# A change to a kernel

A Trainium2 kernel in Tile. Each change is traced through the code before it is run; then its result is given, and at the end why.

## The inputs

From the reference program:

~~~python
D_MODEL = 1024
BATCH = 1
SEQ = 512
DEPTH = 2
D_MIX = D_MODEL
D_SGU = D_MIX // 2
SGU_GROUPS = 4
SGU_GROUP_DIM = D_SGU // SGU_GROUPS
CHUNK = 128
D_ATTN = D_MIX - D_SGU
N_HEADS = 4
HEAD_DIM = D_ATTN // N_HEADS // 2
V_HEAD_DIM = 2 * HEAD_DIM
ROT_DIM = HEAD_DIM // 4
ROPE_THETA = 500000.0
Q_BLOCK = 128
D_FF = 2816
CONV_WIDTH = 3
EPS = 1e-6
D_IN = 2 * D_SGU + 3 * D_ATTN
_first_inputs = first_inputs
_narrow_inputs = first_inputs
DEPTH_2 = 1
D_RNN = D_MODEL // 2
RNN_BLOCKS = 8
RNN_BLOCK = D_RNN // RNN_BLOCKS
CONV_WIDTH_2 = 4
LRU_C = 8.0
N_HEADS_2 = 8
HEAD_DIM_2 = 64
N_KV = 2
REP = N_HEADS_2 // N_KV
D_ATT = N_HEADS_2 * HEAD_DIM_2
CMP_LEN = 32
CMP_STRIDE = 16
CMP_HIDDEN = 256
SLC_BLOCK = 64
SLC_TOPK = 16
WINDOW = 512
Q_BLOCK_2 = 64
D_FF_2 = 4 * D_MODEL
NEG = -1e30
FORCED = 1e4
_drawn_inputs = setup_inputs
def setup_inputs(seed=0):
    out = dict(first_inputs(seed))
    for name, value in second_inputs(seed + 1).items():
        if name != "x":
            out[name + "_2"] = value
    return out
def setup_inputs(seed=0):
    import zlib
    import numpy as np
    out = dict(_drawn_inputs(seed))
    spreads = {}
    factors = {'ada_b_2': 4.934,
     'conv_b_2': 7.848,
     'lru_ba_2': 64.0,
     'lru_bx_2': 24.291,
     'cmp_pos_k_2': 8.0,
     'cmp_pos_v_2': 3.628,
     'norm_rnn_out_2': 4.921,
     'norm_att_out_2': 4.714,
     'post_norm_mix_2': 3.405,
     'pre_norm_mlp_2': 3.27,
     'post_norm_mlp_2': 3.619}
    for name, (base, spread) in spreads.items():
        noise = np.random.default_rng([zlib.crc32(name.encode()), seed]).standard_normal(out[name].shape)
        drawn = base * np.exp(spread * noise) if base else spread * noise
        out[name] = __import__('jax').numpy.asarray(drawn.astype(out[name].dtype))
    for name, factor in factors.items():
        out[name] = (out[name] * factor).astype(out[name].dtype)
    return out
~~~

## The kernel

This version passes the check below. Parts that the changes do not touch are left out, as marked.

~~~python
import concourse.bass as bass
import concourse.tile as tile
from concourse import mybir
import numpy as np
F32 = mybir.dt.float32
F32R = mybir.dt.float32r
I32 = mybir.dt.int32
AF = mybir.ActivationFunctionType
ALU = mybir.AluOpType
AX = mybir.AxisListType
PSUM = bass.MemoryType.PSUM
P = 128
S = 512
D = 1024
KD = D // P
NT = S // P
EPS = 1e-6
BIG = 1e30
DEPTH = 2
FF = 2816
NFF = FF // P
GROUPS = ((0, 8), (8, 16), (16, 22))
# ... lines 23 to 25 left out
NCMP = 31
SCALE = 0.125
LAM_INIT = [0.8 - 0.6 * float(np.exp(-0.3 * l)) for l in range(DEPTH)]
SLOPES = [float(np.float32(2.0 ** (-(h + 1)))) for h in range(HEADS2)]
OFFS = (0, 512, 896, 1152)
TRI = 1280
def _fm(w):
    k, m = w.shape
    return w.reshape(k // P, P, m // P, P).transpose(2, 1, 0, 3).reshape(m // P, P, (k // P) * P)
def _tm(w, step):
    k, n = w.shape
    return w.reshape(k // P // step, step, P, n).transpose(0, 2, 1, 3).reshape(k // P // step, P, step * n)
def _cols(v):
    return np.asarray(v).reshape(-1, P).T
# ... lines 40 to 118 left out
STEPS = "a0 k1 a1 k2 a2 k3 a3 v0 v1 b04 n0 u0 u1 u2 u3 s0 s1 s2 s3 y0 y1 y2 y3 y4 y5 y6 y7"
CUT = None
STEPS2 = "b0 q1 w0 b1 q2 w1 p0 h0 c0 h1 c1 x0 x1 h2 c2 l0 q3 x2 h3 c3 p1 l1 x3 g0 l2 h4 c4 g1 l3 h5 c5 g2 g3 h6 c6 o0 n0 h7 c7"
ONE_BANKS = (3, 2, 2, 1)
ONE = dict(X=16, V=8, QK=10, p=8, pt=4, rp=4, OT=4, vt=4, u=4)
_dbg = None
def program(tc, a, at, out):
    nc = tc.nc
    count = [0]
    def dbg(name, ap):
        if _dbg is not None:
            _dbg(nc, name, ap)
    def nm(s):
        count[0] += 1
        return f"{s}_{count[0]}"
    import contextlib
    with contextlib.ExitStack() as ctx:
        const = ctx.enter_context(tc.tile_pool(name="const", bufs=1))
        wp = ctx.enter_context(tc.tile_pool(name="weights", bufs=3))
        scope = {}
        def enter(stack, name, banks, **bufs):
            scope["pool"] = stack.enter_context(tc.tile_pool(name=name, bufs=1, reuse_waits="tile"))
            scope["bufs"] = bufs
            scope["ps"] = stack.enter_context(tc.tile_pool(name="ps_" + name, bufs=1, space=PSUM, reuse_waits="tile"))
            scope["banks"] = dict(zip(("mm", "sc", "tr", "o"), banks))
        def tl(shape, dt, tag, bufs=None):
            return scope["pool"].tile(shape, dt, tag=tag, name=nm(tag), bufs=bufs or scope["bufs"][tag])
        def bank(tag="mm"):
            return scope["ps"].tile([P, 512], F32, tag=tag, name=nm(tag), bufs=scope["banks"][tag])
        def t2(tag, dt=F32R):
            return tl([P, 512], dt, tag)
        def wide(tag, n=512):
            return tl([P, 528], F32, tag)[:, :n]
        def small(n, tag, bufs):
            return tl([P, 16], F32, tag, bufs)[:, :n]
        def sqt():
            return wp.tile([P, 512], F32, tag="sq", name=nm("sq"), bufs=2)
        def ctile(shape, name, dt=F32):
            return const.tile(shape, dt, name=name, tag=name)
        V, A, G, T = nc.vector, nc.scalar, nc.gpsimd, nc.tensor
        def tt(e, o, i0, i1, op):
            e.tensor_tensor(o, i0, i1, op=op)
        def stt(o, i0, s, i1, op0, op1, **kw):
            V.scalar_tensor_tensor(o, i0, s, i1, op0, op1, **kw)
        def gscale(o, i, s, plus=0.0):
            G.tensor_scalar(o, i, s, plus, op0=ALU.mult, op1=ALU.add)
        def fr(ap):
            return ap.bitcast(F32)
        h = ctile([P, KD, S], "h")
        vec = ctile([P, a["vec"].shape[1]], "vec")
        with tc.high_priority():
            nc.sync.dma_start(vec, a["vec"])
            nc.sync.dma_start(h[:, 0, :], a["x"][:, 0, :])
        def col(n, j=0, w=1):
            return vec[:, at[n] + j:at[n] + j + w]
        ident = ctile([P, P], "ident")
        ones = ctile([P, P], "ones")
        G.memset(ones, 1.0)
        G.affine_select(out=ident, in_=ones, pattern=[[1, P]], base=0, channel_multiplier=-1,
                        compare_op=ALU.is_equal, fill=0.0)
        eps = ctile([P, 1], "eps")
        G.memset(eps, EPS)
        AHEAD = 260
        def prep(src, n=1024):
            with tc.high_priority(offset=AHEAD):
                raw = wp.tile([P, 1024], F32, tag="raw", name=nm("raw"), bufs=3)
                nc.sync.dma_start(raw[:, :n], src)
                hi = wp.tile([P, 1024], F32R, tag="whi", name=nm("whi"), bufs=3)
                gscale(hi[:, :n], raw[:, :n], 1.0)
                lo = wp.tile([P, 1024], F32R, tag="wlo", name=nm("wlo"), bufs=3)
                tt(V, lo[:, :n], raw[:, :n], fr(hi[:, :n]), ALU.subtract)
            return hi, lo
        def mm3(o, sh, sl, mh, ml, first, last):
            T.matmul(o, sh, mh, start=first, stop=False)
            T.matmul(o, sh, ml, start=False, stop=False)
            T.matmul(o, sl, mh, start=False, stop=last)
        def fm_k(o, w, X, kk, k, nk):
            c = slice(kk * P, kk * P + P)
            mm3(o, w[0][:, c], w[1][:, c], X[k][0], X[k][1], k == 0, k == nk - 1)
        def fm_group(srcs, X, tags):
            ws = [prep(s) for s in srcs]
            os = [bank(t) for t in tags]
            for k in range(KD):
                for o, w in zip(os, ws):
                    fm_k(o, w, X, k, k, KD)
            return os
        def fm(src, X, tag="mm"):
            return fm_group([src], X, [tag])[0]
        def split_scaled(src, gcol, tag):
            hi, lo = t2(tag), t2(tag)
            A.activation(hi, src, AF.Copy, scale=gcol)
            stt(lo, src, gcol, fr(hi), ALU.mult, ALU.subtract)
            return hi, lo
        def split(src, tag):
            hi, lo = t2(tag), t2(tag)
            A.copy(hi, src)
            tt(V, lo, src, fr(hi), ALU.subtract)
            return hi, lo
        class Sums:
            def __init__(self, total, temp=sqt):
                self.temp = temp
                self.acc = wp.tile([P, 512], F32, tag="acc", name=nm("acc"), bufs=2)
                self.n, self.total = 0, total
            def add(self, src, scale=1.0):
                t = self.acc if self.n == 0 else self.temp()
                A.activation(t, src, AF.Square, scale=scale)
                self.n += 1
                if self.n == self.total:
                    self.last = t
                elif self.n > 1:
                    tt(G, self.acc, self.acc, t, ALU.add)
            def columns(self, o, c):
                for t in range(NT):
                    s = slice(t * P, t * P + P)
                    T.matmul(o[:, c + t:c + t + 1], self.acc[:, s], ones[:, 0:1], start=True, stop=False)
                    T.matmul(o[:, c + t:c + t + 1], self.last[:, s], ones[:, 0:1], start=False, stop=True)
        def rstd_col(o, src, n):
            A.activation(o, src, AF.Sqrt, bias=eps, scale=1.0 / n)
            V.reciprocal(o, o)
        def rstd_newton(o, src, n, tag):
            w = src.shape[-1]
            x, t, y = (small(w, tag, 6) for _ in range(3))
            V.tensor_scalar(x, src, 1.0 / n, EPS, op0=ALU.mult, op1=ALU.add)
            V.tensor_scalar(y.bitcast(I32), x.bitcast(I32), -0.5, 1597463007.0, op0=ALU.mult, op1=ALU.add)
            c = 1.0
            for _ in range(3):
                tt(V, t, y, y, ALU.mult)
                tt(V, t, t, x, ALU.mult)
                stt(y, t, 3.0 / (c * c), y, ALU.subtract, ALU.mult)
                c = -0.5 * c * c * c
            V.tensor_scalar(o, y, c, None, op0=ALU.mult)
        def spread(c, tag, d=None, e=V):
            d = sqt() if d is None else d
            for t in range(NT):
                e.tensor_scalar(d[:, t * P:t * P + P], ident, c[:, t:t + 1], 0.0, op0=ALU.mult, op1=ALU.add)
            o = bank(tag)
            T.matmul(o, ones, d, start=True, stop=True)
            return o
        def norm_row(sums, tag):
            o = bank(tag)
            sums.columns(o, 0)
            c = small(NT, "rc", 3)
            rstd_col(c, o[:, 0:NT], D)
            return c, spread(c, tag)
        def row():
            return tl([P, 512], F32, "R", 2)
        mod = ctile([P, 48], "mod")
        silu_c = ctile([P, KD], "silu_c")
        A.activation(silu_c, col("c", 0, KD), AF.Silu)
        def ada_steps():
            for p in range(12):
                acc = wide("rp")
                for k in range(KD):
                    raw = t2("vt", F32)
# ... lines 273 to 286 left out
        stack = contextlib.ExitStack()
# ... lines 288 to 290 left out
        G.affine_select(out=maskT[:, 384:512], in_=maskT[:, 384:512], pattern=[[-1, P]], base=0, channel_multiplier=1,
                        compare_op=ALU.is_ge, fill=BIG)
# ... lines 293 to 314 left out
        def rows(tag="p"):
            x, y, z = (wide(tag) for _ in range(3))
            return [y[:, 384:512], z[:, 0:256], y[:, 0:384], x]
        def stacked(dst, top, bottom):
            nc.sync.dma_start(fr(dst[0:64]), fr(top))
            nc.sync.dma_start(fr(dst[64:128]), fr(bottom))
        def softmax(qs, ks, half, bias, p, mn, Z, z0):
            r = slice(64 * half, 64 * half + 64)
            for i in (3, 2, 1, 0):
# ... lines 324 to 331 left out
        def transposed(p, j):
            o = bank("tr")
            n = 512 - P * j
            for i in range(j, NT):
                T.transpose(o[:, (i - j) * P:(i - j + 1) * P], p[i][:, j * P:j * P + P], ident)
            hi, lo = t2("pt")[:, :n], t2("pt")[:, :n]
            A.copy(hi, o[:, :n])
            tt(V, lo, o[:, :n], fr(hi), ALU.subtract)
            return hi, lo
        def mixer(l, X, sums, on_h):
            li = LAM_INIT[l]
            CR, SR = tl([P, 512], F32, "CR", 1), tl([P, 512], F32, "SR", 1)
# ... lines 344 to 362 left out
            def rope(o):
                raw, sh = wide("rp"), wide("rp")
                A.copy(raw, o)
                V.stream_shuffle(sh, raw, shuf)
                tt(V, raw, o, CR, ALU.mult)
                tt(G, sh, sh, SR, ALU.mult)
                tt(G, raw, raw, sh, ALU.add)
                return raw
            def q_of(o):
                r = rope(o)
                hi, lo = t2("rp"), t2("rp")
                A.activation(hi, r, AF.Copy, scale=-SCALE)
                stt(lo, r, -SCALE, fr(hi), ALU.mult, ALU.subtract)
                qs = [t2("QK"), t2("QK")]
                stacked(qs[0], hi[0:64], lo[0:64])
                stacked(qs[1], lo[64:128], hi[64:128])
                return qs
            def k_of(o):
                r = rope(o)
                hi, lo = t2("rp"), t2("QK")
                A.copy(hi, r)
                tt(V, lo, r, fr(hi), ALU.subtract)
                ks = [t2("QK"), t2("QK")]
                for m in range(2):
                    x = hi[64 * m:64 * m + 64]
                    stacked(ks[m], x, x)
                return [(k, lo) for k in ks]
            def qk(hd):
                return q_of(fm(a[f"w_q{l}"][hd], X)), k_of(fm(a[f"w_k{l}"][hd], X))
            OT, Y = [], [None] * 8
            SL = small(16, "SL", 1)
            def attend(hd, qs, ks):
                mn, Z, c = (small(8, "sa", 6) for _ in range(3))
                p1 = rows()
# ... lines 397 to 418 left out
            def subln(h0, h1):
                c = SL[:, 4 * h0:4 * h1]
                rstd_newton(c, c, P, "nw")
                for hd in range(h0, h1):
                    tt(V, OT[hd], OT[hd], spread(SL[:, 4 * hd:4 * hd + 4], "o", t2("pt", F32), G), ALU.mult)
# ... lines 424 to 426 left out
            R = row()
# ... lines 428 to 440 left out
            VA = []
# ... lines 442 to 446 left out
            VT = []
# ... lines 448 to 475 left out
            U = {}
            def gate_u(g):
                o = fm(a[f"w_u{l}"][g], X)
                U[g] = t2("u", F32)
                tt(V, U[g], o, R, ALU.mult)
                A.activation(U[g], U[g], AF.Gelu_apprx_tanh)
            def sgu(g):
                x = bank()
                d = slice(g * P, g * P + P)
                for c in range(NT):
                    T.matmul(x[:, c * P:c * P + P], VT[c][:, d], ws[:, d], start=True, stop=True)
                y = wide("rp")
                b = bs[:, d].unsqueeze(1).to_broadcast([P, 4, P])
                stt(y.rearrange("p (c q) -> p c q", c=4), x.rearrange("p (c q) -> p c q", c=4), col(f"sgu_norm{l}", g),
                    b, ALU.mult, ALU.add)
                tt(G, U[g], y, U[g], ALU.mult)
            QK = {0: qks}
# ... lines 493 to 516 left out
        HID = ["V"] * 4 + ["QK"] * 5 + ["OT"] * 2 + ["u"] * 2
        def ffn(l, X, sums, on_h):
            R = row()
            hid = {}
            def conv(o, j):
                t = wide("p", 514)
                G.memset(t[:, 0:2], 0.0)
                tt(V, t[:, 2:514], o, R, ALU.mult)
                y = wide("p")
                A.activation(y, t[:, 0:512], AF.Identity, bias=col(f"cb{l}", j), scale=col(f"cw{l}0", j))
                stt(y, t[:, 1:513], col(f"cw{l}1", j), y, ALU.mult, ALU.add)
                stt(y, t[:, 2:514], col(f"cw{l}2", j), y, ALU.mult, ALU.add)
                return y
            def finish(j, og, ov):
                g = conv(og, j)
                A.activation(g, g, AF.Silu)
                v = conv(ov, NFF + j)
                tt(G, g, g, v, ALU.mult)
                hid[j] = split(g, HID[j % len(HID)])
            def up(j, then=None):
                os = fm_group([a[f"w_{n}{l}"][j] for n in "gv"], X, [("mm", "sc", "tr")[j % 3]] * 2)
                if then:
                    then()
                finish(j, *os)
            def down(g0, g1, last):
                n = g1 - g0
                for m in range(KD):
                    w = prep(a[f"w_d{l}"][m][:, g0 * P:g1 * P], n * P)
                    o = bank(("mm", "sc", "tr")[m % 3])
                    for k in range(n):
                        c = slice(k * P, k * P + P)
                        mm3(o, w[0][:, c], w[1][:, c], hid[g0 + k][0], hid[g0 + k][1], k == 0, k == n - 1)
                    tt(V, h[:, m, :], o, h[:, m, :], ALU.add)
                    if last:
                        on_h(m)
            def stats():
                _, Rp = norm_row(sums, "o")
                A.copy(R, Rp)
            for j in range(22):
                up(j, stats if j == 0 else None)
                for _ in range(2 if j > 18 else 1 if j else 0):
                    next(ada_it, None)
                if j == 9:
                    down(*GROUPS[0], False)
                if j == 17:
                    down(*GROUPS[1], False)
            down(*GROUPS[2], True)
        class Next:
            def __init__(self, gain):
                self.gain, self.X, self.sums = gain, {}, Sums(KD)
            def __call__(self, m):
                self.X[m] = split_scaled(h[:, m, :], col(self.gain, m), "X")
                self.sums.add(h[:, m, :])
        nx = Next("attn_norm0")
        for m in range(KD):
            if m > 0:
                nc.sync.dma_start(h[:, m, :], a["x"][:, m, :])
            nx(m)
        fin = [None, None]
        def last(m):
            if m == 0:
                fin[0], fin[1] = Sums(KD), Sums(KD)
            fin[0].add(h[:, m, :])
            fin[1].add(h[:, m, :], col("final_norm", m))
        if CUT == "two":
            G.memset(mod, 0.1)
            for m in range(KD):
                last(m)
        for l in range(DEPTH if CUT != "two" else 0):
            n2 = Next(f"ffn_norm{l}")
            mixer(l, nx.X, nx.sums, n2)
            if CUT == "mixer":
                dump = n2.X[7][1]
                nc.sync.dma_start(out[:, 0, :], fr(dump))
                stack.close()
                return
            nx = Next(f"attn_norm{l + 1}") if l + 1 < DEPTH else None
            ffn(l, n2.X, n2.sums, nx or last)
        stack.close()
        dbg("h1", h)
        stack = contextlib.ExitStack()
        enter(stack, "two", (2, 2, 2, 2), X=16, K=6, qt=2, VV=4, QS=8, PC=2, ATT=4, RNN=4, XR=5, p=6, pt=4, lr=6, bi=1, cp=1)
        def modulated(T8, gains, shift, temp):
            X = []
            for k in range(KD):
                t = temp()
                stt(t, h[:, k, :], gains[:, k:k + 1], T8, ALU.mult, ALU.mult)
                hi, lo = t2("X"), t2("X")
                A.activation(hi, t, AF.Identity, bias=shift[:, k:k + 1])
                stt(lo, t, shift[:, k:k + 1], fr(hi), ALU.add, ALU.subtract)
                X.append((hi, lo))
            return X
        G1 = ctile([P, KD], "G1")
        stt(G1, mod[:, 8:16], 1.0, col("pre_norm_mix", 0, KD), ALU.add, ALU.mult)
        tt(V, G1, G1, col("final_norm", 0, KD), ALU.mult)
        o = bank("tr")
        fin[0].columns(o, 0)
        fin[1].columns(o, 4)
        c12 = ctile([P, 16], "c12")
        rstd_col(c12[:, 0:4], o[:, 0:4], D)
        tt(V, c12[:, 8:12], c12[:, 0:4], c12[:, 0:4], ALU.mult)
        tt(V, c12[:, 8:12], o[:, 4:8], c12[:, 8:12], ALU.mult)
        rstd_col(c12[:, 4:8], c12[:, 8:12], D)
        tt(V, c12[:, 12:16], c12[:, 0:4], c12[:, 4:8], ALU.mult)
        X = modulated(spread(c12[:, 12:16], "tr"), G1, mod[:, 0:8], lambda: wide("lr"))
        base = tl([P, 512], F32, "base", 1)
        G.iota(base, pattern=[[-1, 512]], base=384, channel_multiplier=1, allow_small_or_imprecise_dtypes=True)
        G.affine_select(out=base, in_=base, pattern=[[-1, 512]], base=384, channel_multiplier=1,
                        compare_op=ALU.is_ge, fill=256 * BIG)
        def distances(g):
            b = t2("cp", F32)
            G.iota(b, pattern=[[128, 4], [0, 4], [-16, 32]], base=-31, channel_multiplier=1,
                   allow_small_or_imprecise_dtypes=True)
            bv = b.rearrange("p (i h n) -> p i h n", i=4, h=4)
            for z in range(4):
                gscale(bv[:, :, z, :], bv[:, :, z, :], SLOPES[4 * g + z])
            G.affine_select(out=b, in_=b, pattern=[[128, 4], [0, 4], [-16, 32]], base=-31, channel_multiplier=1,
                            compare_op=ALU.is_ge, fill=BIG)
            return b
        valid = ctile([P, 1], "valid")
        G.affine_select(out=valid, in_=ones[:, 0:1], pattern=[[0, 1]], base=-31, channel_multiplier=1,
                        compare_op=ALU.is_ge, fill=0.0)
# ... lines 639 to 658 left out
        def gelu(x, t):
            A.activation(t, x, AF.Square)
            V.tensor_scalar(t, t, 0.044715, 1.0, op0=ALU.mult, op1=ALU.add)
            tt(V, t, t, x, ALU.mult)
            A.activation(t, t, AF.Tanh, scale=float(np.sqrt(2.0 / np.pi)))
            V.tensor_scalar(t, t, 0.5, 0.5, op0=ALU.mult, op1=ALU.add)
            tt(V, x, x, t, ALU.mult)
        def compress(n, xs):
# ... lines 667 to 702 left out
            for g in range(2):
                o = bank()
                for z in range(2):
                    m, c = slice((2 * z + g) * P, (2 * z + g) * P + P), slice(z * P, z * P + 64)
                    mm3(o[:, 0:64], hh[:, m], hl[:, m], w[0][:, c], w[1][:, c], z == 0, z == 1)
                v = tl([P, 128], F32R, "vc", 2)
                A.copy(v[:, 0:64], o[:, 0:64])
                tt(V, v[:, 64:128], o[:, 0:64], fr(v[:, 0:64]), ALU.subtract)
                vc.append(v)
            return vc
        def keys(src):
            o = fm(a[src][0], X)
            hi, lo = t2("qt"), t2("K")
            A.copy(hi, o)
            tt(V, lo, o, fr(hi), ALU.subtract)
            out = []
            for g in range(2):
                k = t2("K")
                x = hi[64 * g:64 * g + 64]
                stacked(k, x, x)
                out.append((k, lo))
            return out
        QS = {}
        def queries(m):
            o = fm(a["w_q2"][m], X)
            hi, lo = t2("qt"), t2("qt")
            A.activation(hi, o, AF.Copy, scale=-SCALE)
            stt(lo, o, -SCALE, fr(hi), ALU.mult, ALU.subtract)
            for z in range(2):
                q = t2("QS")
                x = [w[64 * z:64 * z + 64] for w in ((hi, lo) if m < 2 else (lo, hi))]
                stacked(q, *x)
                QS[2 * m + z] = q
        PC = {}
        def compressed(g, KC):
            o = bank("sc")
            for i in range(NT):
                for z in range(4):
                    c = (4 * i + z) * 32
# ... lines 742 to 761 left out
        ATT = [None] * 4
        asum = Sums(4, lambda: t2("pt", F32))
        OUT = {}
        def bias_of(hd):
            b = t2("bi", F32)
            gscale(b, base, SLOPES[hd])
            return b
        def unit(hd, b, bias, tag="p"):
            g = hd // 4
            mn, Z = (small(4, "sa", 8) for _ in range(2))
# ... lines 772 to 786 left out
        def combine(hd):
            g, z = hd // 4, hd % 4
            o = OUT.pop(hd)
            r = slice(32 * z, 32 * z + 32)
            T.matmul(o, CK[1][g][r, :], PC[g][0][r, :], start=False, stop=False)
            T.matmul(o, CK[1][g][r, :], PC[g][1][r, :], start=False, stop=True)
            if hd % 2 == 0:
                ATT[hd // 2] = t2("ATT", F32)
            t = t2("pt", F32)
            A.copy(t[0:64], o[64:128])
            s = 64 * (hd % 2)
            tt(V, ATT[hd // 2][s:s + 64], o[0:64], t[0:64], ALU.add)
            if hd % 2 == 1:
                asum.add(ATT[hd // 2])
        sp = tl([P, 32], F32, "sp", 1)
        lam = col("lru_lambda", 0, 4)
        y, x1, x2, ng = sp[:, 0:4], sp[:, 4:8], sp[:, 8:12], sp[:, 12:16]
        V.tensor_scalar(ng, lam, -1.0, None, op0=ALU.mult)
        tt(V, y, lam, ng, ALU.min)
        A.activation(y, y, AF.Exp)
        V.tensor_scalar(x1, y, 2.0, None, op0=ALU.add)
        V.reciprocal(x1, x1)
        tt(V, y, y, x1, ALU.mult)
        tt(V, x1, y, y, ALU.mult)
# ... lines 811 to 815 left out
        V.tensor_scalar(x2, x2, 2.0, None, op0=ALU.mult)
        stt(x2, ng, 0.0, x2, ALU.max, ALU.add)
        sp8, nsp8 = sp[:, 16:20], sp[:, 20:24]
        V.tensor_scalar(sp8, x2, 8.0, None, op0=ALU.mult)
        V.tensor_scalar(nsp8, x2, -8.0, None, op0=ALU.mult)
        RNN, XR = {}, {}
        rsum = Sums(4)
        sp4, nsp4 = sp[:, 24:28], sp[:, 28:32]
        V.tensor_scalar(sp4, sp8, 0.5, None, op0=ALU.mult)
# ... lines 825 to 828 left out
        def gate_rnn(m):
            o = fm(a["w_gr"][m], X)
            RNN[m] = t2("RNN", F32)
            A.copy(RNN[m], o)
        def lru_in(m):
            o = fm(a["w_xr"][m], X)
            t = wide("lr", 516)
            G.memset(t[:, 0:3], 0.0)
            A.copy(t[:, 3:515], o)
            y = t2("XR", F32)
            A.activation(y, t[:, 0:512], AF.Identity, bias=col("conv_b", m), scale=col("conv_w0", m))
            for j in range(1, 4):
                stt(y, t[:, j:j + 512], col(f"conv_w{j}", m), y, ALU.mult, ALU.add)
            XR[m] = y
        def lru_gates(m):
# ... lines 844 to 858 left out
            A.activation(gt[0], aa, AF.Square)
            stt(q, gt[0], 1.0, q, ALU.add, ALU.mult)
            stt(y, gt[1], 1.0, y, ALU.add, ALU.mult)
            A.activation(q, q, AF.Sqrt, scale=0.25)
            tt(G, y, y, q, ALU.mult)
            s = t2("XR", F32)
            V.tensor_tensor_scan(s, aa, y, 0.0, ALU.mult, ALU.add)
            XR[m] = s
        def lru_out():
            for m in range(4):
                A.activation(RNN[m], RNN[m], AF.Gelu_apprx_tanh)
            for m in range(4):
                tt(G, RNN[m], XR[m], RNN[m], ALU.mult)
                rsum.add(RNN[m])
        Y = [None] * 8
        def half_norm(sums, tiles, gain, k0):
            o = bank()
            sums.columns(o, 0)
            c = small(4, "rc", 3)
            rstd_newton(c, o[:, 0:4], 512, "nw")
            R = spread(c, "mm")
            for m in range(4):
                tt(V, tiles[m], tiles[m], R, ALU.mult)
                Y[k0 + m] = split_scaled(tiles[m], col(gain, m), "X")
        KS = [keys("w_ks")]
        queries(0)
        KS.append(keys("w_kw"))
        gates = ctile([P, NT, 24], "gates")
        VV = []
        os = [bank(t) for t in ("mm", "o", "mm", "o")]
        for c in range(4):
            w = prep(a["w_vv"][c], 560)
            for kk in range(2):
                k = 2 * c + kk
                n = slice(280 * kk, 280 * kk + 280)
                for t in range(NT):
                    tok = slice(t * P, t * P + P)
                    mm3(os[t][:, 0:280], X[k][0][:, tok], X[k][1][:, tok], w[0][:, n], w[1][:, n], k == 0, k == KD - 1)
# ... lines 897 to 904 left out
        V.tensor_scalar(gates, gates, 0.5, 0.5, op0=ALU.mult, op1=ALU.add)
        def head(hd):
            bias = bias_of(hd)
            unit(hd, 0, bias)
            unit(hd, 1, bias)
        CK = {}
        def do2(step):
# ... lines 912 to 930 left out
            elif c == "o":
                lru_out()
            elif c == "n":
                half_norm(rsum, RNN, "norm_rnn_out", 0)
        for step in STEPS2.split():
            do2(step)
        for m in range(4):
            dbg(f"rnn{m}", RNN[m])
            dbg(f"nsa{m}", ATT[m])
        half_norm(asum, ATT, "norm_att_out", 4)
        R1 = spread(c12[:, 0:4], "o")
        for k in range(KD):
            stt(h[:, k, :], h[:, k, :], col("final_norm", k), R1, ALU.mult, ALU.mult)
        ysum = Sums(KD)
        YO = []
        w = [[], []]
        for m0, tags in ((0, ("mm", "mm", "mm", "sc")), (4, ("mm", "sc", "mm", "mm"))):
            os = [bank(t) for t in tags]
            for z, n in enumerate("ra"):
                ws = [prep(a[f"w_o2{n}"][m0 // 2 + i]) for i in range(2)]
                for m in range(4):
                    for k in range(4):
                        c = slice((m % 2) * 512 + k * P, (m % 2) * 512 + k * P + P)
                        mm3(os[m], ws[m // 2][0][:, c], ws[m // 2][1][:, c], *Y[4 * z + k], z + k == 0, z + k == 4)
            for o in os:
                y = t2("QS", F32)
                A.copy(y, o)
                ysum.add(y)
                YO.append(y)
        gp = ctile([P, 3 * KD], "gp")
        stt(gp[:, 0:8], mod[:, 16:24], 1.0, col("post_norm_mix", 0, KD), ALU.add, ALU.mult)
        stt(gp[:, 8:16], mod[:, 40:48], 1.0, col("post_norm_mlp", 0, KD), ALU.add, ALU.mult)
        stt(gp[:, 16:24], mod[:, 32:40], 1.0, col("pre_norm_mlp", 0, KD), ALU.add, ALU.mult)
        def residual(ys, sums, g, each, temp):
            _, R = norm_row(sums, "tr")
            for m in range(KD):
                t = temp()
                stt(t, ys[m], g[:, m:m + 1], R, ALU.mult, ALU.mult)
                tt(V, h[:, m, :], h[:, m, :], t, ALU.add)
                each(m)
        xsum = Sums(KD)
        residual(YO, ysum, gp[:, 0:8], lambda m: xsum.add(h[:, m, :]), lambda: wide("lr"))
        dbg("x3", h)
        stack.close()
        stack = contextlib.ExitStack()
        enter(stack, "mlp", (3, 2, 2, 1), X=16, H=36, y2=8, t=6)
        _, T8 = norm_row(xsum, "tr")
        X = modulated(T8, gp[:, 16:24], mod[:, 24:32], lambda: t2("t", F32))
        hid = {}
        def ff1(j):
            o = fm(a["w_f1"][j], X, ("mm", "sc", "tr")[j % 3])
            r = t2("t", F32)
            A.activation(r, o, AF.Relu)
            q = t2("t", F32)
            tt(G, q, r, r, ALU.mult)
            hid[j] = split(q, "H")
        y2 = [t2("y2", F32) for _ in range(KD)]
        fsum = Sums(KD)
        def ff2(g0, g1):
            for m in range(KD):
                w = prep(a["w_f2"][m][:, g0 * P:g1 * P])
                o = bank(("mm", "sc", "tr")[m % 3])
                for k in range(8):
                    c = slice(k * P, k * P + P)
                    mm3(o, w[0][:, c], w[1][:, c], hid[g0 + k][0], hid[g0 + k][1], k == 0, k == 7)
                if g0 == 0:
                    A.copy(y2[m], o)
                else:
                    tt(V, y2[m], o, y2[m], ALU.add)
                if g1 == 32:
                    fsum.add(y2[m])
        if CUT == "two":
            for j in range(3):
                ff1(j)
            nc.sync.dma_start(out[:, 0, :], fr(hid[2][1]))
            stack.close()
            return
        for j in range(10):
            ff1(j)
        for g in range(4):
            ff2(8 * g, 8 * g + 8)
            for j in range(8 * g + 10, min(8 * g + 18, 32)):
                ff1(j)
        def store(m):
            nc.sync.dma_start(out[:, m, :], h[:, m, :])
        residual(y2, fsum, gp[:, 8:16], store, lambda: t2("t", F32))
        stack.close()
def kernel(**inputs):
    import concourse.bacc as _bacc
    from concourse.bass_utils import run_bass_kernel_spmd as _run
    arrays, at = _layout(inputs)
    nc = _bacc.Bacc("TRN2", target_bir_lowering=False, num_devices=1)
    a, ins = {}, {}
    for n, v in arrays.items():
        ins[f"in_{n}_dram"] = v
        a[n] = nc.dram_tensor(f"in_{n}_dram", v.shape, mybir.dt.from_np(v.dtype), kind="ExternalInput").ap()
    out = nc.dram_tensor("out_0_dram", (P, KD, S), F32, kind="ExternalOutput").ap()
    with tile.TileContext(nc, schedule_with_timeline_sim=True) as tc:
        program(tc, a, at, out)
    r = _run(nc, [ins], core_ids=[0])
    got = r.results[0]["out_0_dram"]
    return got.transpose(2, 1, 0).reshape(1, S, D)
~~~

## The check

Each version is built for the chip and then run in the instruction-level simulator with its race detector on. The run must end, and the outputs must be finite and agree with the reference within bounds. A version can fail by a data race, a semaphore race, a deadlock, NaN or inf, wrong values, a read of memory that it has not written, or a refusal by the build. The simulator fills memory that was never written with NaN and refuses most reads of bytes that still belong to an earlier tile. Tile gives a tile its slot at its first write; tiles of one tag take their slots in the order in which the code first writes them, while other ready work may be reordered; a deadlock over slots is found when the kernel is built.

## Change 1, to the kernel above

~~~diff
--- before.py
+++ after.py
@@ -179,6 +179,7 @@
         eps = ctile([P, 1], "eps")
         G.memset(eps, EPS)
         AHEAD = 260
+        HALVES = slice(0, 256), slice(256, 512)
         def prep(src, n=1024):
             with tc.high_priority(offset=AHEAD):
                 raw = wp.tile([P, 1024], F32, tag="raw", name=nm("raw"), bufs=3)
@@ -215,23 +216,29 @@
             tt(V, lo, src, fr(hi), ALU.subtract)
             return hi, lo
         class Sums:
-            def __init__(self, total, temp=sqt):
-                self.temp = temp
-                self.acc = wp.tile([P, 512], F32, tag="acc", name=nm("acc"), bufs=2)
-                self.n, self.total = 0, total
-            def add(self, src, scale=1.0):
-                t = self.acc if self.n == 0 else self.temp()
-                A.activation(t, src, AF.Square, scale=scale)
-                self.n += 1
-                if self.n == self.total:
-                    self.last = t
-                elif self.n > 1:
+            def __init__(self, total, temp=sqt, acc=None, extra=None, apart=1):
+                self.temp, self.extra, self.apart, self.total = temp, extra or temp, apart, total
+                self.acc = acc() if acc else wp.tile([P, 512], F32, tag="acc", name=nm("acc"), bufs=2)
+                self.n, self.parts, self.cur = 0, [self.acc], None
+            def add(self, write, ts=slice(0, 512)):
+                if ts.start == 0:
+                    self.n += 1
+                    apart = self.n > self.total - self.apart
+                    t = self.acc if self.n == 1 else (self.extra if apart else self.temp)()
+                    if apart:
+                        self.parts.append(t)
+                else:
+                    t = self.parts[self.n - self.total + self.apart]
+                write(t[:, ts])
+                if 1 < self.n <= self.total - self.apart:
                     tt(G, self.acc, self.acc, t, ALU.add)
-            def columns(self, o, c):
-                for t in range(NT):
-                    s = slice(t * P, t * P + P)
-                    T.matmul(o[:, c + t:c + t + 1], self.acc[:, s], ones[:, 0:1], start=True, stop=False)
-                    T.matmul(o[:, c + t:c + t + 1], self.last[:, s], ones[:, 0:1], start=False, stop=True)
+            def square(self, src, scale=1.0, ts=slice(0, 512)):
+                self.add(lambda t: A.activation(t, src, AF.Square, scale=scale), ts)
+        def columns(o, groups, tiles=range(NT)):
+            todo = [(p, c + n, t) for i in range(max(len(q.parts) for q, _ in groups)) for q, c in groups
+                    for p in q.parts[i:i + 1] for n, t in enumerate(tiles)]
+            for i, (p, c, t) in enumerate(todo):
+                T.matmul(o[:, c:c + 1], p[:, t * P:t * P + P], ones[:, 0:1], start=i == 0, stop=i == len(todo) - 1)
         def rstd_col(o, src, n):
             A.activation(o, src, AF.Sqrt, bias=eps, scale=1.0 / n)
             V.reciprocal(o, o)
@@ -247,16 +254,17 @@
                 stt(y, t, 3.0 / (c * c), y, ALU.subtract, ALU.mult)
                 c = -0.5 * c * c * c
             V.tensor_scalar(o, y, c, None, op0=ALU.mult)
-        def spread(c, tag, d=None, e=V):
+        def spread(c, tag, d=None, e=V, o=None):
             d = sqt() if d is None else d
-            for t in range(NT):
+            n = c.shape[-1]
+            for t in range(n):
                 e.tensor_scalar(d[:, t * P:t * P + P], ident, c[:, t:t + 1], 0.0, op0=ALU.mult, op1=ALU.add)
-            o = bank(tag)
-            T.matmul(o, ones, d, start=True, stop=True)
+            o = bank(tag)[:, 0:n * P] if o is None else o
+            T.matmul(o, ones, d[:, 0:n * P], start=True, stop=True)
             return o
         def norm_row(sums, tag):
             o = bank(tag)
-            sums.columns(o, 0)
+            columns(o, [(sums, 0)])
             c = small(NT, "rc", 3)
             rstd_col(c, o[:, 0:NT], D)
             return c, spread(c, tag)
@@ -540,15 +548,22 @@
                 finish(j, *os)
             def down(g0, g1, last):
                 n = g1 - g0
-                for m in range(KD):
-                    w = prep(a[f"w_d{l}"][m][:, g0 * P:g1 * P], n * P)
-                    o = bank(("mm", "sc", "tr")[m % 3])
+                steps = [(m, slice(0, 512)) for m in range(KD)]
+                if last and l == DEPTH - 1:
+                    steps[6:] = [(m, ts) for ts in HALVES for m in (6, 7)]
+                ws, os = {}, {}
+                for m, ts in steps:
+                    if ts.start == 0:
+                        ws[m] = prep(a[f"w_d{l}"][m][:, g0 * P:g1 * P], n * P)
+                        os[m] = bank(("mm", "sc", "tr")[m % 3])
+                    w, o = ws[m], os[m]
                     for k in range(n):
                         c = slice(k * P, k * P + P)
-                        mm3(o, w[0][:, c], w[1][:, c], hid[g0 + k][0], hid[g0 + k][1], k == 0, k == n - 1)
-                    tt(V, h[:, m, :], o, h[:, m, :], ALU.add)
+                        mm3(o[:, ts], w[0][:, c], w[1][:, c], hid[g0 + k][0][:, ts], hid[g0 + k][1][:, ts],
+                            k == 0, k == n - 1)
+                    tt(V, h[:, m, ts], o[:, ts], h[:, m, ts], ALU.add)
                     if last:
-                        on_h(m)
+                        on_h(m, ts) if l == DEPTH - 1 else on_h(m)
             def stats():
                 _, Rp = norm_row(sums, "o")
                 A.copy(R, Rp)
@@ -566,18 +581,18 @@
                 self.gain, self.X, self.sums = gain, {}, Sums(KD)
             def __call__(self, m):
                 self.X[m] = split_scaled(h[:, m, :], col(self.gain, m), "X")
-                self.sums.add(h[:, m, :])
+                self.sums.square(h[:, m, :])
         nx = Next("attn_norm0")
         for m in range(KD):
             if m > 0:
                 nc.sync.dma_start(h[:, m, :], a["x"][:, m, :])
             nx(m)
         fin = [None, None]
-        def last(m):
+        def last(m, ts=slice(0, 512)):
             if m == 0:
-                fin[0], fin[1] = Sums(KD), Sums(KD)
-            fin[0].add(h[:, m, :])
-            fin[1].add(h[:, m, :], col("final_norm", m))
+                fin[0], fin[1] = (Sums(KD, apart=2, extra=lambda: t2("X", F32)) for _ in range(2))
+            fin[0].square(h[:, m, ts], ts=ts)
+            fin[1].square(h[:, m, ts], col("final_norm", m), ts=ts)
         if CUT == "two":
             G.memset(mod, 0.1)
             for m in range(KD):
@@ -596,29 +611,41 @@
         dbg("h1", h)
         stack = contextlib.ExitStack()
         enter(stack, "two", (2, 2, 2, 2), X=16, K=6, qt=2, VV=4, QS=8, PC=2, ATT=4, RNN=4, XR=5, p=6, pt=4, lr=6, bi=1, cp=1)
-        def modulated(T8, gains, shift, temp):
-            X = []
+        c12 = ctile([P, 24], "c12")
+        def modulated(X, ts, T8, gains, shift, temp):
             for k in range(KD):
-                t = temp()
-                stt(t, h[:, k, :], gains[:, k:k + 1], T8, ALU.mult, ALU.mult)
-                hi, lo = t2("X"), t2("X")
+                t = temp()[:, ts]
+                stt(t, h[:, k, ts], gains[:, k:k + 1], T8, ALU.mult, ALU.mult)
+                if ts.start == 0:
+                    X.append((t2("X"), t2("X")))
+                hi, lo = (w[:, ts] for w in X[k])
                 A.activation(hi, t, AF.Identity, bias=shift[:, k:k + 1])
                 stt(lo, t, shift[:, k:k + 1], fr(hi), ALU.add, ALU.subtract)
-                X.append((hi, lo))
-            return X
+        def rstd_half(o, v):
+            A.activation(o, v, AF.Sqrt, scale=1.0 / D)
+            V.reciprocal(o, o)
         G1 = ctile([P, KD], "G1")
         stt(G1, mod[:, 8:16], 1.0, col("pre_norm_mix", 0, KD), ALU.add, ALU.mult)
         tt(V, G1, G1, col("final_norm", 0, KD), ALU.mult)
-        o = bank("tr")
-        fin[0].columns(o, 0)
-        fin[1].columns(o, 4)
-        c12 = ctile([P, 16], "c12")
-        rstd_col(c12[:, 0:4], o[:, 0:4], D)
-        tt(V, c12[:, 8:12], c12[:, 0:4], c12[:, 0:4], ALU.mult)
-        tt(V, c12[:, 8:12], o[:, 4:8], c12[:, 8:12], ALU.mult)
-        rstd_col(c12[:, 4:8], c12[:, 8:12], D)
-        tt(V, c12[:, 12:16], c12[:, 0:4], c12[:, 4:8], ALU.mult)
-        X = modulated(spread(c12[:, 12:16], "tr"), G1, mod[:, 0:8], lambda: wide("lr"))
+        X = []
+        for z, ts in enumerate(HALVES):
+            o = bank("tr")
+            columns(o, [(fin[0], 0), (fin[1], 2)], (2 * z, 2 * z + 1))
+            s1, s2 = c12[:, 2 * z:2 * z + 2], c12[:, 4 + 2 * z:6 + 2 * z]
+            v, c = c12[:, 8 + 2 * z:10 + 2 * z], c12[:, 12 + 2 * z:14 + 2 * z]
+            V.tensor_scalar(v, o[:, 0:2], EPS, EPS * EPS * D, op0=ALU.mult, op1=ALU.add)
+            tt(V, v, o[:, 2:4], v, ALU.add)
+            rstd_half(c, v)
+            V.tensor_copy(s1, o[:, 0:2])
+            V.tensor_copy(s2, o[:, 2:4])
+            modulated(X, ts, spread(c, "o"), G1, mod[:, 0:8], lambda: wide("lr"))
+        rstd_col(c12[:, 0:4], c12[:, 0:4], D)
+        for _ in range(2):
+            tt(V, c12[:, 4:8], c12[:, 4:8], c12[:, 0:4], ALU.mult)
+        gp = ctile([P, 3 * KD], "gp")
+        stt(gp[:, 0:8], mod[:, 16:24], 1.0, col("post_norm_mix", 0, KD), ALU.add, ALU.mult)
+        stt(gp[:, 8:16], mod[:, 40:48], 1.0, col("post_norm_mlp", 0, KD), ALU.add, ALU.mult)
+        stt(gp[:, 16:24], mod[:, 32:40], 1.0, col("pre_norm_mlp", 0, KD), ALU.add, ALU.mult)
         base = tl([P, 512], F32, "base", 1)
         G.iota(base, pattern=[[-1, 512]], base=384, channel_multiplier=1, allow_small_or_imprecise_dtypes=True)
         G.affine_select(out=base, in_=base, pattern=[[-1, 512]], base=384, channel_multiplier=1,
@@ -710,8 +737,18 @@
                 tt(V, v[:, 64:128], o[:, 0:64], fr(v[:, 0:64]), ALU.subtract)
                 vc.append(v)
             return vc
+        first = {}
+        def project_first(names):
+            ws = [prep(src) for src in names.values()]
+            os = [bank(t) for t in ("mm", "mm", "sc")]
+            for ts in HALVES:
+                for k in range(KD):
+                    for o, w in zip(os, ws):
+                        c = slice(k * P, k * P + P)
+                        mm3(o[:, ts], w[0][:, c], w[1][:, c], X[k][0][:, ts], X[k][1][:, ts], k == 0, k == KD - 1)
+            first.update(zip(names, os))
         def keys(src):
-            o = fm(a[src][0], X)
+            o = first.pop(src)
             hi, lo = t2("qt"), t2("K")
             A.copy(hi, o)
             tt(V, lo, o, fr(hi), ALU.subtract)
@@ -724,7 +761,7 @@
             return out
         QS = {}
         def queries(m):
-            o = fm(a["w_q2"][m], X)
+            o = first.pop(m) if m in first else fm(a["w_q2"][m], X)
             hi, lo = t2("qt"), t2("qt")
             A.activation(hi, o, AF.Copy, scale=-SCALE)
             stt(lo, o, -SCALE, fr(hi), ALU.mult, ALU.subtract)
@@ -797,7 +834,7 @@
             s = 64 * (hd % 2)
             tt(V, ATT[hd // 2][s:s + 64], o[0:64], t[0:64], ALU.add)
             if hd % 2 == 1:
-                asum.add(ATT[hd // 2])
+                asum.square(ATT[hd // 2])
         sp = tl([P, 32], F32, "sp", 1)
         lam = col("lru_lambda", 0, 4)
         y, x1, x2, ng = sp[:, 0:4], sp[:, 4:8], sp[:, 8:12], sp[:, 12:16]
@@ -869,17 +906,18 @@
                 A.activation(RNN[m], RNN[m], AF.Gelu_apprx_tanh)
             for m in range(4):
                 tt(G, RNN[m], XR[m], RNN[m], ALU.mult)
-                rsum.add(RNN[m])
+                rsum.square(RNN[m])
         Y = [None] * 8
         def half_norm(sums, tiles, gain, k0):
             o = bank()
-            sums.columns(o, 0)
+            columns(o, [(sums, 0)])
             c = small(4, "rc", 3)
             rstd_newton(c, o[:, 0:4], 512, "nw")
             R = spread(c, "mm")
             for m in range(4):
                 tt(V, tiles[m], tiles[m], R, ALU.mult)
                 Y[k0 + m] = split_scaled(tiles[m], col(gain, m), "X")
+        project_first({"w_ks": a["w_ks"][0], 0: a["w_q2"][0], "w_kw": a["w_kw"][0]})
         KS = [keys("w_ks")]
         queries(0)
         KS.append(keys("w_kw"))
@@ -941,79 +979,124 @@
         R1 = spread(c12[:, 0:4], "o")
         for k in range(KD):
             stt(h[:, k, :], h[:, k, :], col("final_norm", k), R1, ALU.mult, ALU.mult)
-        ysum = Sums(KD)
-        YO = []
-        w = [[], []]
-        for m0, tags in ((0, ("mm", "mm", "mm", "sc")), (4, ("mm", "sc", "mm", "mm"))):
+        sums = [Sums(KD, apart=2, temp=lambda: t2("pt", F32), acc=lambda: wide("lr"), extra=lambda: wide("p"))
+                for _ in range(3)]
+        Z = [t2("QS", F32) for _ in range(KD)]
+        def y_out(o, m, ts):
+            g = gp[:, m:m + 1]
+            sums[0].square(o[:, ts], ts=ts)
+            sums[1].square(o[:, ts], g, ts=ts)
+            sums[2].add(lambda t: stt(t, o[:, ts], g, h[:, m, ts], ALU.mult, ALU.mult), ts)
+            A.activation(Z[m][:, ts], o[:, ts], AF.Copy, scale=g)
+        full = slice(0, 512)
+        for ms, tags in (((0, 1, 2, 3), ("mm", "mm", "sc", "sc")), ((4, 5), ("mm", "mm")), ((6, 7), ("sc", "sc"))):
             os = [bank(t) for t in tags]
-            for z, n in enumerate("ra"):
-                ws = [prep(a[f"w_o2{n}"][m0 // 2 + i]) for i in range(2)]
-                for m in range(4):
-                    for k in range(4):
-                        c = slice((m % 2) * 512 + k * P, (m % 2) * 512 + k * P + P)
-                        mm3(os[m], ws[m // 2][0][:, c], ws[m // 2][1][:, c], *Y[4 * z + k], z + k == 0, z + k == 4)
-            for o in os:
-                y = t2("QS", F32)
-                A.copy(y, o)
-                ysum.add(y)
-                YO.append(y)
-        gp = ctile([P, 3 * KD], "gp")
-        stt(gp[:, 0:8], mod[:, 16:24], 1.0, col("post_norm_mix", 0, KD), ALU.add, ALU.mult)
-        stt(gp[:, 8:16], mod[:, 40:48], 1.0, col("post_norm_mlp", 0, KD), ALU.add, ALU.mult)
-        stt(gp[:, 16:24], mod[:, 32:40], 1.0, col("pre_norm_mlp", 0, KD), ALU.add, ALU.mult)
-        def residual(ys, sums, g, each, temp):
-            _, R = norm_row(sums, "tr")
-            for m in range(KD):
-                t = temp()
-                stt(t, ys[m], g[:, m:m + 1], R, ALU.mult, ALU.mult)
-                tt(V, h[:, m, :], h[:, m, :], t, ALU.add)
-                each(m)
-        xsum = Sums(KD)
-        residual(YO, ysum, gp[:, 0:8], lambda m: xsum.add(h[:, m, :]), lambda: wide("lr"))
+            ws = {}
+            halved = ms[0] == 6
+            if not halved:
+                todo = [(n, m, full) for n in range(2) for m in ms]
+            else:
+                todo = [(n, m, ts) for ts in HALVES for n in range(2) for m in ms]
+            for n, m, ts in todo:
+                if m % 2 == 0 and ts.start == 0:
+                    ws[n, m // 2] = prep(a["w_o2" + "ra"[n]][m // 2])
+                w = ws[n, m // 2]
+                for k in range(4):
+                    c = slice((m % 2) * 512 + k * P, (m % 2) * 512 + k * P + P)
+                    y = [q[:, ts] for q in Y[4 * n + k]]
+                    mm3(os[m - ms[0]][:, ts], w[0][:, c], w[1][:, c], *y, n + k == 0, n + k == 4)
+                if n == 1 and halved:
+                    y_out(os[m - ms[0]], m, ts)
+            if not halved:
+                for o, m in zip(os, ms):
+                    y_out(o, m, full)
+        Rs = []
+        cy = tl([P, 16], F32, "cy", 1)
+        for z, ts in enumerate(HALVES):
+            o = bank("tr")
+            columns(o, list(zip(sums, (0, 2, 4))), (2 * z, 2 * z + 1))
+            q = 8 * z
+            r, u, v, c = (cy[:, q + 2 * i:q + 2 * i + 2] for i in range(4))
+            A.activation(r, o[:, 0:2], AF.Sqrt, bias=eps, scale=1.0 / D)
+            V.reciprocal(r, r)
+            tt(V, u, o[:, 2:4], r, ALU.mult)
+            stt(u, o[:, 4:6], 2.0, u, ALU.mult, ALU.add)
+            tt(V, u, u, r, ALU.mult)
+            tt(V, v, u, c12[:, 4 + 2 * z:6 + 2 * z], ALU.add)
+            rstd_col(c, v, D)
+            b = bank("o")
+            spread(r, None, o=b[:, 0:256])
+            spread(c, None, o=b[:, 256:512])
+            Rs.append(b)
+        X = []
+        for z, ts in enumerate(HALVES):
+            for k in range(KD):
+                if z == 0:
+                    X.append((t2("X"), t2("X")))
+                t = wide("lr")[:, ts]
+                tt(V, t, Z[k][:, ts], Rs[z][:, 0:256], ALU.mult)
+                tt(G, h[:, k, ts], h[:, k, ts], t, ALU.add)
+                stt(t, h[:, k, ts], gp[:, 16 + k:17 + k], Rs[z][:, 256:512], ALU.mult, ALU.mult)
+                hi, lo = (w[:, ts] for w in X[k])
+                A.activation(hi, t, AF.Identity, bias=mod[:, 24 + k:25 + k])
+                stt(lo, t, mod[:, 24 + k:25 + k], fr(hi), ALU.add, ALU.subtract)
         dbg("x3", h)
-        stack.close()
-        stack = contextlib.ExitStack()
-        enter(stack, "mlp", (3, 2, 2, 1), X=16, H=36, y2=8, t=6)
-        _, T8 = norm_row(xsum, "tr")
-        X = modulated(T8, gp[:, 16:24], mod[:, 24:32], lambda: t2("t", F32))
         hid = {}
+        HID2 = ["K"] * 3 + ["VV"] * 2 + ["qt", "PC"] + ["XR"] * 2 + ["RNN"] * 2 + ["ATT"] * 2 + ["p"] * 3
+        def relu2(j, o):
+            r = wide("lr")
+            A.activation(r, o, AF.Relu)
+            q = wide("lr")
+            tt(G, q, r, r, ALU.mult)
+            hid[j] = split(q, HID2[j % len(HID2)])
         def ff1(j):
-            o = fm(a["w_f1"][j], X, ("mm", "sc", "tr")[j % 3])
-            r = t2("t", F32)
-            A.activation(r, o, AF.Relu)
-            q = t2("t", F32)
-            tt(G, q, r, r, ALU.mult)
-            hid[j] = split(q, "H")
-        y2 = [t2("y2", F32) for _ in range(KD)]
-        fsum = Sums(KD)
+            relu2(j, fm(a["w_f1"][j], X, ("mm", "sc", "tr", "o")[j % 4]))
+        y2 = [t2("QS", F32) for _ in range(KD)]
+        fsum = Sums(KD, apart=2, temp=lambda: t2("pt", F32))
         def ff2(g0, g1):
-            for m in range(KD):
-                w = prep(a["w_f2"][m][:, g0 * P:g1 * P])
-                o = bank(("mm", "sc", "tr")[m % 3])
+            steps = [(m, full) for m in range(KD)]
+            if g1 == 32:
+                steps[6:] = [(m, ts) for ts in HALVES for m in (6, 7)]
+            ws, os = {}, {}
+            for m, ts in steps:
+                if ts.start == 0:
+                    ws[m] = prep(a["w_f2"][m][:, g0 * P:g1 * P])
+                    os[m] = bank(("mm", "sc", "tr", "o")[m % 4])
+                w, o = ws[m], os[m]
                 for k in range(8):
                     c = slice(k * P, k * P + P)
-                    mm3(o, w[0][:, c], w[1][:, c], hid[g0 + k][0], hid[g0 + k][1], k == 0, k == 7)
+                    mm3(o[:, ts], w[0][:, c], w[1][:, c], hid[g0 + k][0][:, ts], hid[g0 + k][1][:, ts], k == 0, k == 7)
                 if g0 == 0:
                     A.copy(y2[m], o)
                 else:
-                    tt(V, y2[m], o, y2[m], ALU.add)
+                    tt(V, y2[m][:, ts], o[:, ts], y2[m][:, ts], ALU.add)
                 if g1 == 32:
-                    fsum.add(y2[m])
+                    fsum.square(y2[m][:, ts], ts=ts)
+                    A.activation(y2[m][:, ts], y2[m][:, ts], AF.Copy, scale=gp[:, 8 + m:9 + m])
+        project_first({j: a["w_f1"][j] for j in range(3)})
+        for j in range(3):
+            relu2(j, first.pop(j))
         if CUT == "two":
-            for j in range(3):
-                ff1(j)
             nc.sync.dma_start(out[:, 0, :], fr(hid[2][1]))
             stack.close()
             return
-        for j in range(10):
+        for j in range(3, 10):
             ff1(j)
         for g in range(4):
             ff2(8 * g, 8 * g + 8)
             for j in range(8 * g + 10, min(8 * g + 18, 32)):
                 ff1(j)
-        def store(m):
-            nc.sync.dma_start(out[:, m, :], h[:, m, :])
-        residual(y2, fsum, gp[:, 8:16], store, lambda: t2("t", F32))
+        for z, ts in enumerate(HALVES):
+            o = bank("tr")
+            columns(o, [(fsum, 0)], (2 * z, 2 * z + 1))
+            r = cy[:, 8 * z:8 * z + 2]
+            rstd_col(r, o[:, 0:2], D)
+            R = spread(r, "o")
+            for m in range(KD):
+                t = y2[m][:, ts]
+                tt(V, t, t, R, ALU.mult)
+                tt(G if m % 3 == 1 else V, t, h[:, m, ts], t, ALU.add)
+                nc.sync.dma_start(out[:, m, ts], t)
         stack.close()
 def kernel(**inputs):
     import concourse.bacc as _bacc
~~~

### Trace

1. Inventory, in diff order.
   - `HALVES` is added: column slices 0:256 and 256:512.
   - `Sums` is rewritten with `acc`, `extra`, `apart` and a `parts` list. `add` takes a writer and `ts`; `square` wraps it; `columns` becomes a free function over several sums and chosen token tiles, with one start and one stop.
   - `spread` takes 2 or 4 columns and an optional PSUM slice.
   - `norm_row` calls the new `columns`.
   - `down` splits m=6,7 into halves for the last group of the last layer; `on_h(m, ts)` is called there.
   - `Next` uses `square`. `last` takes `ts`, with `apart=2` and extras in tag `X`.
   - The start of "two": `c12` grows to 24 columns, `modulated` works by half, `rstd_half` is new, `gp` moves up.
   - `project_first` fills three banks (mm, mm, sc) by halves; `keys` and `queries` pop from `first`.
   - `combine`, `lru_out` and `half_norm` use the new calls.
   - Output projection: three sums (acc in `lr`, extras in `p`, temps in `pt`), `Z` in `QS`, `y_out`, halves for m=6,7.
   - `cy`, `Rs` (tag `o`) and X by halves replace `residual`.
   - The pool "mlp" disappears; `hid` uses `HID2` tags, `y2` uses `QS`, `fsum` has `apart=2`, and the output is stored by halves.

2. `columns` flags: does a single start suffice for several columns of one bank? For `fin`, z=0, `todo` begins (fin0.acc, column 0, tile 0) with `start=i == 0`, and everything later has start=False. The Trainium skill's PSUM page says `first_mm` clears the written-bits of the whole 2 KiB bank on the quadrants written, and that a matmul without it overwrites where the bit is clear and adds where set. All outputs span 128 partitions. Column 1's first matmul therefore overwrites, and its parts 1 and 2 add. The flags hold.

3. Halves within a bank: does the second half's start damage the first? In `project_first`, k=0..7 for columns 0:256 finish before 256:512 starts, per bank. The second start clears bits, not data, and no more accumulation goes into 0:256. In `down`, m=6 and m=7 have separate banks, from 6%3=0 `mm` and 7%3=1 `sc`. In the output projection the two `sc` banks are separate, and `n + k == 0` / `n + k == 4` each hold once per half (n=1, k=3 closes it). In `Rs`, each 256-column spread is a single start/stop matmul. These hold.

4. `Sums.add` on whole tiles. With total 8 and the default `apart=1`: n=1 writes `acc`; n=2..7 write temps and satisfy `1 < self.n <= self.total - self.apart`; n=8 is appended, so parts is [acc, t8]. That is the earlier acc/last pair. For `asum` and `rsum`, total 4, n=4 is appended. Correct.

5. `Sums.add` on halves, `fin[0]` with `apart=2`. What order do calls arrive in? `steps[6:] = [(m, ts) for ts in HALVES for m in (6, 7)]` gives (6,0:256), (7,0:256), (6,256:512), (7,256:512).
   - m=0: n=1, `acc`. m=1..5: n=2..6, temps added into `acc`.
   - (6, first half): n=7 > 6, so a new tile p6 is parts[1]; columns 0:256 are written.
   - (7, first half): n=8, a new tile p7 is parts[2]; columns 0:256 are written.
   - (6, second half): `ts.start` is 256, so the else branch runs: `t = self.parts[self.n - self.total + self.apart]`. Here n is still 8, index 8-8+2 = 2, so p7[:, 256:512] receives m=6's square.
   - (7, second half): n is still 8, index 2 again; p7[:, 256:512] is overwritten with m=7's square.

   The index would suit an order 6,6,7,7 (n=7 gives 1, n=8 gives 2). The actual order leaves p6[:, 256:512] without any writer.

6. Is that half read? In "two", z=1 calls `columns(o, [(fin[0], 0), (fin[1], 2)], (2, 3))`. For i=1, `q.parts[1:2]` is p6, and the stationary operand is `p[:, t * P:t * P + P]` with t=2 and t=3: columns 256:384 and 384:512 of p6. No other line writes p6: `self.parts` is touched only in `add`, and `tt(G, self.acc, self.acc, t, ALU.add)` is skipped for n above 6. So the read reaches bytes the tile never wrote. Its slot is of tag `X` with 16 slots, where the `X` tiles of earlier norms lived, so those bytes still belong to an earlier tile. By the check's terms such a read is refused.

7. Could anything move the write or the read aside? `fin[0].square(h[:, m, ts], ts=ts)` passes `ts` unchanged, and `on_h(m, ts) if l == DEPTH - 1` is the branch for layer 1, with `nx` None so `last` is used. Nothing resets n. The missing writer is independent of scheduling.

8. The same pattern recurs. In the output projection `todo` is `for ts in HALVES for n in range(2) for m in ms`, so `y_out` runs 6, 7, 6, 7; each of the three sums leaves its parts[1] second half unwritten, in tag `p`. In the last `ff2`, 6, 7, 6, 7 does the same to `fsum`, in tag `pt`. Both come after `fin`.

9. Pool lifetime: the `X` extras belong to the first section's pool, yet are read after `stack.close()`. The Trainium skill does not say what follows; the printed lines do not settle whether the slots are held for those late readers. It is only an added risk at the same read.

10. Algebra. In "two", v = s2 + EPS·s1 + EPS²·D, and over D this equals (s2/D) + eps·(s1/D + eps), the inverse square of the old product of two rstds. Later, c12[:, 4:8] = s2·r1², and v = r·(2·Σ(ogy) + r·Σ(go)²) + c12[:, 4:8] is the sum of squares of y + r·g·o. Both match. Each VectorE operation here has at most one PSUM input, as that page demands; GpSimd gets only SBUF in `tt(G, h..., t)`.

11. Slots. `p`: three sums with two extras each, 6 of 6. `lr`: three accs of 6, leaving three. `HID2` over j=0..15 takes K 6, VV 4, qt 2, PC 2, XR 4 of 5, RNN 4, ATT 4, p 6; j=16 is written after `ff2(0, 8)` has read hid[0]. `Z` takes 8 `QS`, and `y2` follows once `Z` is read. Weight tiles in the halved steps hold two of three. No cycle appears in the printed lines; the body of `do2` and several helpers are left out.

12. Weighing: the unwritten second half of parts[1] is certain on every schedule, and is met first at the z=1 `columns` on `fin`. Lost squares (wrong sums) would be the consequence only if the read were let through. The forecast is a refused read of bytes never written by their tile, at the start of the second block.

Verdict before the run: it reads memory that it has not written, or goes out of bounds (chance of passing: 4 in 100).

### Result

The version read memory that it had not written, or went out of bounds.

~~~text
RuntimeError: Attempt to read data for sbuf tensor X_1778_9456 (id: 1451) accessed memory that's potentially conflicting with
  - X_1259_6461 (line 145, 
~~~

## Trying a fix

Steps 5 and 6 found it: `X_1778_9456` is likely a `parts[1]` of `fin`, its unwritten half still covered by `X_1259_6461`, to which the cut message's line 145 belongs. Second halves must advance their own index; mending `add` also cures step 8's places.

~~~diff
--- before.py
+++ after.py
@@ -229,5 +229,6 @@
                         self.parts.append(t)
                 else:
-                    t = self.parts[self.n - self.total + self.apart]
+                    self.n += 1
+                    t = self.parts[self.n - self.total]
                 write(t[:, ts])
                 if 1 < self.n <= self.total - self.apart:
~~~

With a total of 8, the second halves of m=6 and m=7 now raise `n` to 9 and 10 and take `parts[1]` and `parts[2]`. The guard on `self.acc` stays false, and full-width calls are untouched. No tile is added. The remaining risk is step 9's late read of `X` extras after `stack.close()`, which the build accepted, and anything later that the refused read hid; a pass is likely. Chance of passing: 82 in 100.

The patched version passed the check.

The run confirms that giving the two second halves different indices cures the fault: the patched version passed the check, and was not run on a chip. The patch adds no order and gives up nothing of the change. It relies on both second halves coming after both first halves, as they do at all three halved places. Those places were tested together, none alone.

## Why change 1 failed

The deciding rule, that leftover bytes may not be read, is stated by the check. Before the change, each `add` squared a full 512-column tile in one write, so `acc` and `last` had no half that could stay unwritten when `columns` read them.

A chip's results would be wrong too: by the code, for the tokens of the second half each sum of `fin` loses the square of m=6 and takes in stale bytes.

The trace in hindsight. Steps 5 and 6 decided it.

Two steps have false words. Step 6 says "`self.parts` is touched only in `add`", but `__init__` also sets it and `columns` reads it through `q.parts`; neither writes the missing half. Step 11 says "Weight tiles in the halved steps hold two of three"; that is so in `down`, `ff2` and the output projection, but `project_first` also goes by halves and holds three of three.

Step 8's repeats are real; the same patch removes them.

Step 9 left open the read after `stack.close()`. Where tiles placed by offset overlap, a first write waits for the last use of the tiles written earlier on its bytes. The patched version keeps the read and passed. Step 11 found no slot cycle while the body of `do2` was left out; the patched version's build agrees.

To carry over. When an accumulator is fed by halves and the index of the second half is derived from a running count, run the actual call order by hand and check that each half of each kept tile is written before `columns` reads that half.
